# A change to a kernel

A Trainium2 kernel in raw Bass. Each change is traced through the code before it is run; then its result is given, and at the end why.

## The inputs

From the reference program:

~~~python
D_MODEL = 1024
BATCH = 1
SEQ = 1024
DEPTH = 2
DEC_BATCH = 8
DEC_SEQ = 16
PAST_LEN = 512
CHUNK = 64
EPS = 1e-6
N_AB = (DEPTH + 1) // 2
N_C = DEPTH // 2
DN_HEADS = 8
DN_DK = 64
DN_DV = 64
CONV_W = 4
DN_QKV = DN_HEADS * (2 * DN_DK + DN_DV)
GLA_HEADS = 8
GLA_DK = 32
GLA_DV = 64
GLA_RANK = 16
GLA_NORMALIZER = 16.0
AB_SIZES = (DN_HEADS * DN_DK, DN_HEADS * DN_DK, DN_HEADS * DN_DV,
            DN_HEADS, DN_HEADS, DN_HEADS * DN_DV,
            GLA_HEADS * GLA_DK, GLA_HEADS * GLA_DK, GLA_HEADS * GLA_DV,
            GLA_RANK, GLA_HEADS * GLA_DV)
AB_IN = sum(AB_SIZES)
AB_MIX = DN_HEADS * DN_DV + GLA_HEADS * GLA_DV
C_HEADS = 16
C_HD = 64
C_BAND_CHUNKS = 8
C_PAST = C_BAND_CHUNKS * CHUNK
C_BAND = C_PAST + CHUNK
MAX_REL = 128
D_FF = ((8 * D_MODEL // 3 + 255) // 256) * 256
kernel_name = 'hybrid_streaming_gdn_gla_chunkattn_step'
~~~

The reference program's inputs, by name, type and shape:

~~~text
x_prompt: float32 [1, 1024, 1024]
x_sample: float32 [8, 16, 1024]
state_dn_conv: float32 [1, 8, 3, 1536]
state_dn: float32 [1, 8, 8, 64, 64]
state_gla: float32 [1, 8, 8, 32, 64]
cache_c_k: float32 [1, 8, 512, 16, 64]
cache_c_v: float32 [1, 8, 512, 16, 64]
ab_norm: float32 [1, 1024]
ab_w_in: float32 [1, 1024, 3616]
dn_conv_w: float32 [1, 4, 1536]
dn_a_log: float32 [1, 8]
dn_dt_bias: float32 [1, 8]
dn_out_norm: float32 [1, 64]
gla_gk_w2: float32 [1, 16, 256]
gla_gk_b: float32 [1, 256]
gla_out_norm: float32 [1, 64]
ab_w_out: float32 [1, 1024, 1024]
c_norm: float32 [1, 1024]
c_w_qkv: float32 [1, 1024, 3072]
c_rel_bias: float32 [1, 16, 257]
c_w_out: float32 [1, 1024, 1024]
ffn_norm: float32 [2, 1024]
ffn_w_gu: float32 [2, 1024, 5632]
ffn_w_down: float32 [2, 2816, 1024]
final_norm: float32 [1024]
~~~

## The kernel

This version passes the check below. Parts that the changes do not touch are left out, as marked.

~~~python
from contextlib import ExitStack, contextmanager
import numpy as np
import concourse.bass as bass
from concourse import mybir
F32 = mybir.dt.float32
F32R = mybir.dt.float32r
U8 = mybir.dt.uint8
ALU = mybir.AluOpType
ACT = mybir.ActivationFunctionType
AX_X = mybir.AxisListType.X
ds = bass.ds
P = 128
D = 1024
KT = D // P
LP, BS, LS = 1024, 8, 16
T = LP + BS * LS
NT = T // P
NPT = LP // P
G, GN = 3, T // 3
# ... lines 20 to 75 left out
class Env:
    def __init__(self, nc, dram):
        self.nc, self.d = nc, dram
        self.top = ExitStack()
        self.scr = {}
        self.times = {}
# ... lines 82 to 85 left out
        before = self.nc.snapshot_sems()
# ... lines 87 to 103 left out
        return tuple(self.sb(ctx, f"{name}_{part}", [P, KT, T], F32R) for part in ("high", "low"))
    def keep_warm(self, count, bank=7):
        for _ in range(count):
            self.nc.tensor.matmul(self.PS[:, bank, :], self.ident, self.cf[:, 0:512], start=True, stop=True)
    def dram(self, name, shape, kind="Internal"):
        self.scr[name] = self.nc.dram_tensor(f"{name}_dram", shape, F32, kind=kind).ap()
        return self.scr[name]
class Part:
    def __init__(self, sync, gpsimd, tensor, scalar, vector, credits):
        self.sync, self.gpsimd, self.tensor, self.scalar, self.vector = sync, gpsimd, tensor, scalar, vector
        self.credits = credits
# ... lines 115 to 147 left out
def load_norm(e, hT, wraw, ws):
    nc, d, PS, xT, ident = e.nc, e.d, e.PS, e.xT, e.ident
# ... lines 150 to 158 left out
    TPG = GN // P
    SETS, ROOM = 3, 7
    row, rt = e.mix_row, e.mix_by_token
    with e.stage() as ctx:
# ... lines 163 to 169 left out
        x_in = [e.sem(ctx, f"x_in{t}") for t in range(NT)]
        w_in = [e.sem(ctx, f"w_conv_in{s}") for s in range(2)]
        (consts, rec_in, gains_in, gains_turned, gains_kept, masks_kept, eps_set, squared, rooted, inverted, spread, row_kept,
         turned, kept_first, kept_second, x_gained, high, low, saved, w_high, w_low) = e.sem(
# ... lines 174 to 187 left out
        def _(sp):
            def load(t):
                sp.dma_start(tok[:, t % ROOM], xp[tile(t)] if t < NPT else xs).then_inc(x_in[t], 16)
            def save(a, b):
# ... lines 192 to 194 left out
                sp.dma_start(saved_x[:, :, c], xT[:, :, c]).then_inc(saved, 16)
# ... lines 196 to 213 left out
        def _(pe):
# ... lines 215 to 226 left out
            for t in range(NT):
                pe.wait_ge(x_in[t], 16)
# ... lines 229 to 243 left out
        def _(act):
            def square(t):
                act.wait_ge(x_in[t], 16)
# ... lines 247 to 249 left out
                if t % TPG == TPG - 1:
# ... lines 251 to 253 left out
                    nc.scalar.activation(rt[:, c], ss[:, c], ACT.Sqrt, scale=1.0 / D, bias=eps[:, 0:1]).then_inc(rooted, 1)
            def keep_row(j):
                act.wait_ge(spread, j + 1)
                nc.scalar.copy(row[:, j * GN:(j + 1) * GN], row_bank(j)).then_inc(row_kept, 1)
            square(0)
            square(1)
            for t in range(NT):
                act.wait_ge(turned, 2 * t + 1)
                nc.scalar.copy(xT[:, 0:4, tile(t)], half(t, 0)).then_inc(kept_first, 1)
# ... lines 263 to 265 left out
                nc.scalar.copy(hi[:, :, tile(t)], gained[:, t % 2]).then_inc(high, 1)
# ... lines 267 to 270 left out
        def _(dve):
            def low_part(t):
                dve.wait_ge(high, t + 1)
                nc.vector.tensor_tensor(lo[:, :, tile(t)], gained[:, t % 2], hi[:, :, tile(t)], ALU.subtract).then_inc(low, 1)
# ... lines 275 to 278 left out
            for t in range(NT):
                dve.wait_ge(turned, 2 * t + 2)
                nc.vector.tensor_copy(xT[:, 4:8, tile(t)], half(t, 1)).then_inc(kept_second, 1)
                if t >= 2:
                    dve.wait_ge(low, t - 1)
# ... lines 284 to 297 left out
        def _(pool):
            pool.wait_ge(x_in[TPG], 16)
            for s in range(2):
                pool.dma_start(wraw[:, s], wv[:, :, s * P:(s + 1) * P]).then_inc(w_in[s], 16)
            for s in range(2):
# ... lines 303 to 305 left out
                nc.gpsimd.tensor_tensor(ws[:, s, 1], wraw[:, s], ws[:, s, 0], ALU.subtract).then_inc(w_low, 1)
def product_split(nc, PS, banks, w, src, kts, between=None):
# ... lines 308 to 317 left out
def split_tile(e, pool, i, s, raw, ws, w_in, mm, high, split, ahead=0):
# ... lines 319 to 322 left out
    e.nc.gpsimd.tensor_copy(ws[:, s, 0], raw[:, s]).then_inc(high, 1)
    pool.wait_ge(high, n + 1)
# ... lines 325 to 330 left out
class Normed:
    def __init__(self, e, ctx, gain, hT):
        at = list(e.gain_of).index(gain) * KT
        self.e, self.nc, self.PS, self.xT = e, e.nc, e.PS, e.xT
        self.gain, self.hT = e.gains[:, at:at + KT], hT
        self.row, self.by_token = e.norm_row, e.norm_by_token
        self.eps = e.sb(ctx, "norm_eps", [P, 1])
        (self.eps_set, self.summed, self.rooted, self.inverted, self.spread, self.kept, self.high, self.low) = e.sem(
            ctx, "norm_eps_set", "norm_summed", "norm_rooted", "norm_inverted", "norm_spread", "norm_row_kept", "hT_high",
            "hT_low")
    def bank(self, j):
        return self.PS[:, 7 - j % 2, 0:GN]
    def sums(self, pe):
        for t in range(NT):
            m = self.nc.tensor.matmul(self.PS[:, 6, t:t + 1], self.row[:, t * P:(t + 1) * P], self.e.ones[:, 0:1],
                                      start=True, stop=True)
        m.then_inc(self.summed, 1)
# ... lines 348 to 356 left out
    def high_part(self, act, k):
        self.nc.scalar.activation(self.hT[0][:, k], self.xT[:, k], ACT.Copy, scale=self.gain[:, k:k + 1]).then_inc(self.high, 1)
    def high_piece(self, act, j, k):
        c = slice(j * GN, (j + 1) * GN)
        self.nc.scalar.activation(self.hT[0][:, k, c], self.xT[:, k, c], ACT.Copy, scale=self.gain[:, k:k + 1]).then_inc(self.high, 1)
    def root(self, act):
        act.wait_ge(self.eps_set, 1)
        act.wait_ge(self.summed, 1)
        self.nc.scalar.activation(self.by_token[:], self.PS[:, 6, 0:NT], ACT.Sqrt, scale=1.0 / D, bias=self.eps[:, 0:1]
                                  ).then_inc(self.rooted, 1)
    def keep_group(self, act, j):
        act.wait_ge(self.spread, j + 1)
        self.nc.scalar.copy(self.row[:, j * GN:(j + 1) * GN], self.bank(j)).then_inc(self.kept, 1)
    def set_eps(self, dve):
        self.nc.vector.memset(self.eps[:], EPS).then_inc(self.eps_set, 1)
    def low_part(self, dve, k):
        dve.wait_ge(self.high, k + 1)
        self.nc.vector.scalar_tensor_tensor(out=self.hT[1][:, k], in0=self.xT[:, k], scalar=self.gain[:, k:k + 1],
                                            in1=self.hT[0][:, k], op0=ALU.mult, op1=ALU.subtract).then_inc(self.low, 1)
    def low_piece(self, dve, j, k):
        c = slice(j * GN, (j + 1) * GN)
        dve.wait_ge(self.high, j * KT + k + 1)
        self.nc.vector.scalar_tensor_tensor(out=self.hT[1][:, k, c], in0=self.xT[:, k, c], scalar=self.gain[:, k:k + 1],
                                            in1=self.hT[0][:, k, c], op0=ALU.mult, op1=ALU.subtract).then_inc(self.low, 1)
# ... lines 381 to 383 left out
def ffn(e, ctx, w_gu, w_down, hT, norm, raw, w, room, wd, act_t, seam=None, follow=None):
    nc, d, PS, xT, ident = e.nc, e.d, e.PS, e.xT, e.ident
    wv = w_gu.rearrange("(k p) n -> p k n", p=P)
    final = follow is None
    TPG = GN // P
    ahead = int(seam is not None)
# ... lines 390 to 412 left out
    def group(j):
        return slice(j * GN, (j + 1) * GN)
# ... lines 415 to 446 left out
    def gpsimd(pool):
# ... lines 448 to 465 left out
        def split_next(n):
# ... lines 467 to 470 left out
            p.tensor_tensor(w[:, n, 1], raw[:, n], w[:, n, 0], ALU.subtract).then_inc(follow.w_low, 1)
# ... lines 472 to 476 left out
        def add_square_piece(j, n):
# ... lines 478 to 480 left out
            p.tensor_tensor(row[:, group(j)], row[:, group(j)], part[:, n % 2], ALU.add).then_inc(sq_added, 1)
# ... lines 482 to 499 left out
    def tensor(pe):
        def gate_up(i, f, first=False):
            for s, banks in enumerate((A, B)):
# ... lines 503 to 509 left out
                def weights(k):
                    if first and s == 0:
                        pe.wait_ge(norm.low, k + 1)
# ... lines 513 to 517 left out
        def first_gate():
            pe.wait_ge(gu_split, 1)
            for j in range(G):
                seam.wait_group(pe, j)
                for k in range(KT):
                    pe.wait_ge(norm.low, j * KT + k + 1)
# ... lines 524 to 608 left out
    def scalar(act):
# ... lines 610 to 625 left out
        def square(n):
# ... lines 627 to 631 left out
            nc.scalar.activation(row[:] if n == 0 else squares[n % 2], xT[:, n], ACT.Square).then_inc(x_squared, 1)
        def square_piece(j, n):
# ... lines 634 to 637 left out
            nc.scalar.activation(part[:, n % 2] if n else row[:, group(j)], x, ACT.Square).then_inc(x_squared, 1)
# ... lines 639 to 672 left out
    def vector(dve):
# ... lines 674 to 682 left out
        def activation(i, f, between=None):
            dve.wait_ge(gu_mm, i * 4 + f * 2 + 3)
            dve.wait_ge(act_lo, i * 2 + f + 1)
            nc.vector.tensor_tensor(groups(sg), groups(row[:]), PS[:, A:A + G, 0:GN], ALU.mult).then_inc(gate_scaled, 1)
# ... lines 687 to 690 left out
            nc.vector.tensor_tensor(groups(sg), groups(sg), PS[:, B:B + G, 0:GN], ALU.mult).then_inc(multiplied, 1)
# ... lines 692 to 695 left out
        def add_piece(j, n):
            dve.wait_ge(down_mm, DOWN0 + j * KT + n + 1)
            x = xT[:, n, group(j)]
            nc.vector.tensor_tensor(x, x, PS[:, (j * KT + n) % BANKS, 0:GN], ALU.add).then_inc(x_added, 1)
# ... lines 700 to 763 left out
class Follow:
    def __init__(self, norm, view, w_high, w_low, load):
        self.norm, self.view, self.w_high, self.w_low, self.load = norm, view, w_high, w_low, load
        self.wait_bank = self.wait_squares = self.wait_room = None
class Seam:
    def __init__(self, gu_split, hi_done, wait_group, wait_squares, wait_last):
        self.gu_split, self.hi_done = gu_split, hi_done
        self.wait_group, self.wait_squares, self.wait_last = wait_group, wait_squares, wait_last
def project_add(e, ctx, w, src, pair, ws, raw, sq, next_view, next_raw, norm):
    nc, PS, xT, row = e.nc, e.PS, e.xT, e.norm_row
    wv = w.rearrange("(k p) n -> p k n", p=P)
    hi, lo = pair
    in0, in1, high, split, src_high, src_low, mm, mm_part, added, squared, sq_added, gu_split, hi_done = e.sem(
# ... lines 777 to 802 left out
    def tensor(pe):
        def multiply(i, s, first=False):
            pe.wait_ge(split, i * 2 + s + 1)
            pe.wait_ge(added, i * 2 + s + 1)
# ... lines 807 to 811 left out
        def multiply_last():
            pe.wait_ge(split, KT)
            pe.wait_ge(added, KT)
# ... lines 815 to 833 left out
    def scalar(act):
# ... lines 835 to 837 left out
        for n in range(LAST):
            act.wait_ge(added, n + 3)
            if n > 2:
                act.wait_ge(sq_added, n - 2)
            nc.scalar.activation(sq[:, n % 2] if n else row[:], xT[:, n], ACT.Square).then_inc(squared, 1)
        act.wait_ge(sq_added, KT - 3)
        for j in range(G):
# ... lines 845 to 847 left out
            act.wait_ge(added, KT + 2 + j)
            c = slice(j * GN, (j + 1) * GN)
            nc.scalar.activation(sq[:, 1, c], xT[:, LAST, c], ACT.Square).then_inc(squared, 1)
            for k in range(3, KT):
                norm.high_piece(act, j, k)
    def vector(dve):
# ... lines 854 to 862 left out
        for n in range(LAST):
            dve.wait_ge(mm, n + 3)
            b = 3 * (n % 2)
            nc.vector.tensor_tensor(groups(xT[:, n]), groups(xT[:, n]), PS[:, b:b + G, 0:GN], ALU.add).then_inc(added, 1)
# ... lines 867 to 869 left out
        for j in range(G):
            wait_product(dve, j)
            x = xT[:, LAST, j * GN:(j + 1) * GN]
            nc.vector.tensor_tensor(x, x, PS[:, 3 + j, 0:GN], ALU.add).then_inc(added, 1)
# ... lines 874 to 886 left out
    def dve_credits(dve):
        dve.sem_inc(added, 2)
    def wait_group(pe, j):
        pe.wait_ge(added, KT + 1)
    def wait_squares(pe):
        pe.wait_ge(sq_added, KT - 2 + G)
    def wait_last(pe):
        pe.wait_ge(added, KT + 1 + G)
# ... lines 895 to 897 left out
def conv_projection(e, ctx, hT, wraw, ws, rest_raw):
    nc, d, PS, ident = e.nc, e.d, e.PS, e.ident
# ... lines 900 to 915 left out
    (state_in, state_turned, state_kept, w0, w1, mm, raw_ready, state_put, conv_step, conv_done, gathered, silu_done,
     turned, tok_ready, squared, ss_done, stored0, stored1, rows_out, new_turned, new_kept, pad, w_high, w_low) = e.sem(
# ... lines 918 to 940 left out
    def gpsimd(pool):
        pool.sem_inc(squared, 2)
        pool.sem_inc(w_high, 2)
        pool.sem_inc(w_low, 2)
        def square(i, s):
# ... lines 946 to 960 left out
        def split(i, s, more=True):
            split_tile(e, pool, i, s, wraw, ws, w_in, mm, w_high, w_low, 1)
            if more:
                pool.wait_ge(w_low, i * 2 + s + 1)
# ... lines 965 to 984 left out
    def tensor(pe):
# ... lines 986 to 1004 left out
        def multiply(i, s, between=None):
            pe.wait_ge(w_low, i * 2 + s + 1)
# ... lines 1007 to 1059 left out
    def vector(dve):
# ... lines 1061 to 1066 left out
        def keep_raw(i, s):
# ... lines 1068 to 1072 left out
            nc.vector.tensor_tensor(raws[:, s, :, o:], PS[:, b + 2, LP - 2 * GN:GN].rearrange("p (b l) -> p b l", b=BS),
                                    row[:, LP:T].rearrange("p (b l) -> p b l", b=BS), ALU.mult).then_inc(raw_ready, 1)
# ... lines 1075 to 1102 left out
        def sums(i, s):
            n = i * 2 + s
            dve.wait_ge(squared, n + 3)
            nc.vector.reduce_sum(e.ss[:, :, ds(n * 2, 2)], sq[:, s].rearrange("p (t h c) -> p t h c", t=NT, h=2),
                                 AX_X).then_inc(ss_done, 1)
# ... lines 1108 to 1138 left out
    done = ConvDone(weights_read, weights_in, misc_read, sums_done, turned_kept, misc_ready, rows_stored)
    return Part(sync, gpsimd, tensor, scalar, vector,
                dict(gpsimd=nothing, tensor=nothing, scalar=nothing, vector=nothing)), done
class ConvDone:
    def __init__(self, weights_read, weights_in, misc_read, sums_done, turned_kept, misc_ready, rows_stored):
        self.weights_read, self.weights_in, self.misc_read, self.sums_done = weights_read, weights_in, misc_read, sums_done
        self.turned_kept, self.misc_ready, self.rows_stored = turned_kept, misc_ready, rows_stored
def rest_projection(e, ctx, hT, raw, out, ws_first, base, done):
    nc, d, PS, ident, misc = e.nc, e.d, e.PS, e.ident, e.misc
# ... lines 1148 to 1164 left out
    w_high, w_low, mm, copied = e.sem(ctx, "w_high", "w_low", "rest_mm", "rest_copied")
# ... lines 1166 to 1185 left out
    def gpsimd(pool):
        def load(b, h):
            k = slice(h * KH, (h + 1) * KH)
            pool.dma_start(raw[:, h], wv[:, k, COLS[b]:COLS[b] + 512]).then_inc(w_in[h], 16)
        for b in range(4):
            for q in range(4):
# ... lines 1192 to 1196 left out
                if b == 0 and q == 0:
                    done.weights_in(pool)
                    done.weights_read(pool)
                if b == 0 and q == 2:
                    done.misc_read(pool)
                    done.sums_done(pool)
                if b == 1 and q == 0:
                    done.turned_kept(pool)
                    done.rows_stored(pool)
# ... lines 1206 to 1208 left out
                nc.gpsimd.tensor_tensor(piece(b, 1, q), src, piece(b, 0, q), ALU.subtract).then_inc(w_low, 1)
                if b < 3 and q % 2:
                    pool.wait_ge(w_low, n + 1)
                    load(b + 1, h)
    def sync(sp):
        done.sums_done(sp)
        done.rows_stored(sp)
# ... lines 1216 to 1224 left out
    def tensor(pe):
        def row_tile(b, t, k):
            n = b * NT + t
            c = slice(t * P, (t + 1) * P)
# ... lines 1229 to 1233 left out
        def token_products():
            done.misc_ready(pe)
# ... lines 1236 to 1245 left out
        done.turned_kept(pe)
        for q in range(4):
            pe.wait_ge(w_low, q + 1)
# ... lines 1249 to 1252 left out
        for b in range(4):
            for t in range(3 if b == 0 else 0, NT):
                pe.wait_ge(copied, b * NT + t - 2)
                for k in range(KT):
                    if t == 0 and k % 2 == 0:
                        pe.wait_ge(w_low, b * 4 + k // 2 + 1)
# ... lines 1259 to 1295 left out
    def vector(dve):
        done.sums_done(dve)
        nc.vector.memset(eps[:], EPS).then_inc(eps_set, 1)
        done.rows_stored(dve)
# ... lines 1300 to 1330 left out
class Tally:
    def __init__(self, sem, per):
        self.sem, self.per = sem, per
    def wait(self, eng, k, n=None):
        if k >= 0:
            eng.wait_ge(self.sem, k * self.per + (self.per if n is None else n))
def recurrences(e, ctx, at_, ahead):
    nc, d, PS, ident, c = e.nc, e.d, e.PS, e.ident, e.const
    qkv, rest = e.scr["qkv"], e.scr["rest"]
# ... lines 1340 to 1400 left out
    S = sb("dn_state", [P, H // 2, 2, DK])
# ... lines 1402 to 1452 left out
    def blocks(b0, rows=slice(0, P), w=Q):
        return PS[rows, b0, 0:H * w].rearrange("p (h t) -> p h t", h=H)
    def quad(b):
        return slice(Q * b, Q * b + Q)
    def of_parity(ap, x):
        return ap.rearrange("p m (q y l) -> p m q y l", y=2, l=LS)[:, :, :, x]
    def dn_rows(h):
        return slice(DK * (h % 2), DK * (h % 2) + DK), h // 2
    def gla_rows(h):
        return slice(GK * (h % 4), GK * (h % 4) + GK), h // 4
# ... lines 1463 to 1473 left out
    def each(turn):
        for n in range(-1, NT + 1):
            turn(n if 0 <= n < NT else None, n + 1 if n + 1 < NT else None, n - 1 if n >= 1 else None)
    def sync(sp):
        def load(k):
            t = order[k]
            r = slice(t * P, (t + 1) * P)
# ... lines 1481 to 1508 left out
        def store_keys(x):
            i, b = divmod(x, BS // 2)
            sp.wait_ge(keys_kept, x + 1)
            sp.dma_start(e.scr["kT"][i][:, 2 * b:2 * b + 2], keys(x).rearrange("p (b r) -> p b r", b=2)
                         ).then_inc(keys_out[x % 3], 16)
        def store_rows(s):
            o_ready.wait(sp, s)
            go_kept.wait(sp, s)
            sp.dma_start(e.scr["o"][order[s] * P:(order[s] + 1) * P], ob[:, s % 2]).then_inc(o_out[s % 2], 16)
        def turn(i, n, s):
            if i == NT - 1:
# ... lines 1520 to 1524 left out
                ahead.load_rows(sp, 0)
                ahead.load_rows(sp, 1)
                ahead.load_gains(sp)
                for x in units(i):
                    store_keys(x)
                    if x + 3 < NU:
                        load_keys(x + 3)
                    if x == units(i)[3]:
# ... lines 1533 to 1542 stand in the diff
                load(n + 1)
            c_ = i if i is not None else -1
            for x in units(c_):
                store_keys(x)
            if s != NT - 1:
                for x in units(c_ + 1)[:3]:
                    load_keys(x)
# ... lines 1550 to 1552 left out
                         .rearrange("b p v -> p b v")).then_inc(states_in, 16)
        for m in range(2):
            sp.dma_start(GSs[:, m], d["state_gla"][0].rearrange("b h k v -> b (h k) v")[:, m * P:(m + 1) * P]
                         .rearrange("b p v -> p b v")).then_inc(states_in, 16)
        each(turn)
        s_added.wait(sp, NT - 1)
        gs_added.wait(sp, NT - 1)
# ... lines 1560 to 1565 stand in the diff
    def gpsimd(pool):
        tt_ = nc.gpsimd.tensor_tensor
        def spread(k):
            upto = c("upto_s" if sample(k) else "upto_p")
            g = col(e.gdn, k)
            dec_sum.wait(pool, k - 1)
# ... lines 1572 to 1626 left out
        def turn(i, n, s):
# ... lines 1628 to 1635 left out
        each(turn)
    def tensor(pe):
# ... lines 1638 to 1673 left out
        def gram(k, moving, done):
# ... lines 1675 to 1677 left out
            x.then_inc(done.sem, 1)
# ... lines 1679 to 1734 left out
        def z_half(k):
            t64_ready.wait(pe, k)
            l32_put.wait(pe, k)
            for h in range(H):
                x = mm(blocks(0, slice(64, P), 64)[:, h], bt[0:64, k % 2, h, 64:P], tt64[:, h], start=True, stop=True)
            x.then_inc(z64_mm.sem, 1)
        def du_half(k):
            z64_kept.wait(pe, k)
            diag_put.wait(pe, k)
            for h in range(H):
                x = mm(blocks(0, slice(0, 64), 64)[:, h], z64[64:P, h], u[64:P, k % 2, h, 64:P], start=True, stop=True)
            x.then_inc(du64_mm.sem, 1)
        def pairs(k, r):
# ... lines 1748 to 1758 left out
            for x, j in enumerate(jobs):
                for m in range(2):
                    for h in range(4):
                        rows = slice(GK * h, GK * h + GK)
# ... lines 1763 to 1779 left out
        def sample_reads(src, states, nrows, bank, first=False):
            tiles_ = P // nrows
            for x in range(2):
                for m in range(H // tiles_):
                    for b in range(B):
                        for r in range(tiles_):
                            rows = slice(nrows * r, nrows * r + nrows)
                            y = mm(PS[quad(b), bank + r, m * DK:(m + 1) * DK], src[rows, x, m, quad(b)],
                                   states[rows, m, 2 * b + x], start=(first and x == 0 and m == 0), stop=(x == 1),
# ... lines 1789 to 1929 left out
        def turn(i, n, s):
# ... lines 1931 to 2003 left out
    def scalar(act):
# ... lines 2005 to 2016 left out
        def keep_z_half(k):
            z64_mm.wait(act, k)
            du64_mm.wait(act, k - 1)
            copy(z64[64:P], blocks(0, slice(64, P), 64)).then_inc(z64_kept.sem, 1)
# ... lines 2021 to 2112 left out
        def last_turn(i, s):
# ... lines 2114 to 2117 left out
            ahead.square(act, 0)
# ... lines 2119 to 2121 left out
            ahead.root(act, 0)
# ... lines 2123 to 2125 left out
            ahead.square(act, 1)
# ... lines 2127 to 2129 left out
            ahead.root(act, 1)
# ... lines 2131 to 2134 left out
            ahead.high(act, 0)
            ahead.square(act, 2)
            ahead.root(act, 2)
            keep_w(i)
            ahead.high(act, 1)
        def turn(i, n, s):
# ... lines 2141 to 2153 left out
            if s == NT - 1:
                ahead.weight(act, 0)
                ahead.high(act, 2)
# ... lines 2157 to 2181 left out
        each(turn)
    def vector(dve):
# ... lines 2184 to 2219 left out
        def merge64(k):
            du64_mm.wait(dve, k)
            v.tensor_copy(u[0:64, k % 2, :, 64:P], blocks(0, slice(0, 64), 64)).then_inc(u_done.sem, 1)
# ... lines 2223 to 2304 left out
        def add_state(k):
            s_mm.wait(dve, k)
            sd_ready.wait(dve, k)
            for h in range(2):
                r = slice(h * DK, (h + 1) * DK)
                x = tt_(S[r, :, h], Sd[r, :, h], PS[r, 6, :].rearrange("p (m h v) -> p m h v", m=4, h=2)[:, :, h], ALU.add)
            x.then_inc(s_added.sem, 1)
        def add_gla_state(k):
            gst_mm.wait(dve, k)
            gsd_ready.wait(dve, k)
            for h in range(4):
                r = slice(h * GK, (h + 1) * GK)
# ... lines 2317 to 2339 left out
        def last_turn(i, s):
# ... lines 2341 to 2345 left out
            ahead.sums(dve, 0)
            put_level(i, 3)
            output(s)
            ahead.gate(dve, 0)
            put_level(i, 4)
            ahead.sums(dve, 1)
# ... lines 2352 to 2354 left out
            ahead.gate(dve, 1)
            place(i, 1)
            merge64(i)
            ahead.low(dve, 0)
            place(i, 2)
            ahead.sums(dve, 2)
            place(i, 3)
            ahead.gate(dve, 2)
        def turn(i, n, s):
# ... lines 2364 to 2369 left out
            if s == NT - 1:
                ahead.low(dve, 1)
# ... lines 2372 to 2378 left out
            if s is not None:
# ... lines 2380 to 2382 left out
                if s == NT - 1:
                    ahead.low(dve, 2)
# ... lines 2385 to 2405 left out
        each(turn)
# ... lines 2407 to 2411 left out
    def read(eng):
        gst_mm.wait(eng, NT - 1)
    def banks_read(eng):
        for x in (go_kept, o_ready, s_added, gs_added):
            x.wait(eng, NT - 1)
# ... lines 2417 to 2420 left out
        for s in range(3):
            eng.wait_ge(keys_out[s], 16 * len(range(s, NU, 3)))
    ahead.done = Done(rows_stored, read, banks_read, stored)
    return Part(sync, gpsimd, tensor, scalar, vector,
                dict(gpsimd=nothing, tensor=nothing, scalar=nothing, vector=nothing))
class Done:
# ... lines 2427 to 2434 stand in the diff
def mixer_out(e, ctx, hT, at_):
    nc, d, PS, ident, xT = e.nc, e.d, e.PS, e.ident, e.xT
    NH, WIDTH, TPG = 2 * H, 2 * H * DK, GN // P
    hi, lo = [x[:].rearrange("p k t -> p (k t)").rearrange("p (g k t) -> p g k t", g=G, k=KT) for x in hT]
    wv = d["ab_w_out"][0].rearrange("(k p) n -> p k n", p=P)
    w_hi = [e.at("w_mix_high", [P, KT, P], at_["w_mix"][2 * n], F32R) for n in range(KT)]
    w_lo = [e.at("w_mix_low", [P, KT, P], at_["w_mix"][2 * n + 1], F32R) for n in range(KT)]
    rows = e.at("mix_rows", [P, 2, WIDTH], at_["mix_rows"])
    gate = e.at("gate_rows", [P, 2, WIDTH], at_["gate_rows"])
    sq = e.at("o_sq", [P, WIDTH], at_["o_sq"])
    part = e.at("x_sq", [P, 2, GN], at_["x_sq"])
    gain = e.at("head_gains", [P, 2], at_["head_gains"])
    ss = e.at("o_ss", [P, 2, NH], at_["o_ss"])
    eps = e.at("o_eps", [P, 1], at_["o_eps"])
    o_in, gate_in = e.sem(ctx, "o_in0", "o_in1"), e.sem(ctx, "gate_in0", "gate_in1")
    w_in = [e.sem(ctx, f"w_in{n}") for n in range(KT)]
    x_in = [e.sem(ctx, f"x_in{n}") for n in range(KT)]
    (gain_in, eps_set, squared, summed, rooted, inverted, normed, gated, turned, high, low, w_high, w_low,
     mm, added, x_squared, sq_added) = e.sem(
# ... lines 2454 to 2460 stand in the diff
        return slice(j * GN, (j + 1) * GN)
    def tiles(j):
        return range(j * TPG, (j + 1) * TPG)
    def turned_bank(t, h):
        return PS[:, 1 + h if t < TPG else 4 + t % 2 * 2 + h, :].rearrange("p (k t) -> p k t", k=4)
    def oT_half(part_, t, h):
# ... lines 2467 to 2473 stand in the diff
            sp.wait_ge(turned, 2 * (t - 1))
        sp.dma_start(rows[:, t % 2], e.scr["o"][t * P:(t + 1) * P]).then_inc(o_in[t % 2], 16)
        if t >= 2:
            sp.wait_ge(gated, t - 1)
        sp.dma_start(gate[:, t % 2], e.scr["rest"][t * P:(t + 1) * P, 0:2].rearrange("t g c -> t (g c)")
                     ).then_inc(gate_in[t % 2], 16)
    def load_gains(sp):
# ... lines 2481 to 2489 stand in the diff
            ahead.done.banks_read(pe)
        for h in range(2):
            if 0 < t < TPG:
                pe.wait_ge(low, (t - 1) * 2 + h + 1)
            elif t >= TPG + 2:
                pe.wait_ge(low, (t - 2) * 2 + h + 1)
# ... lines 2496 to 2498 left out
    def weight(act, n):
        act.wait_ge(w_in[n], 16)
        if n >= 6:
            ahead.done.read(act)
        nc.scalar.copy(w_hi[n][:], w_raw[:, n]).then_inc(w_high, 1)
    def square_o(act, t):
        act.wait_ge(o_in[t % 2], 16 * (t // 2 + 1))
        if t:
            act.wait_ge(summed, t)
        nc.scalar.activation(sq[:], rows[:, t % 2], ACT.Square).then_inc(squared, 1)
    def root(act, t):
        act.wait_ge(eps_set, 1)
        act.wait_ge(summed, t + 1)
        nc.scalar.activation(ss[:, t % 2], ss[:, t % 2], ACT.Sqrt, scale=1.0 / DK, bias=eps[:, 0:1]).then_inc(rooted, 1)
    def high_part(act, t):
        if t == 0:
            act.wait_ge(gain_in, 16 * 4)
        if t == TPG:
            ahead.done.read(act)
            ahead.done.banks_read(act)
            ahead.done.stored(act)
        for h in range(2):
            act.wait_ge(turned, 2 * t + h + 1)
            nc.scalar.activation(oT_half(hi, t, h), turned_bank(t, h), ACT.Copy, scale=gain[:, h:h + 1]).then_inc(high, 1)
    def sums(dve, t):
        if t == 0:
            nc.vector.memset(eps[:], EPS).then_inc(eps_set, 1)
        dve.wait_ge(squared, t + 1)
        nc.vector.reduce_sum(ss[:, t % 2], heads(sq[:]), AX_X).then_inc(summed, 1)
    def norm_gate(dve, t):
        s = t % 2
        dve.wait_ge(rooted, t + 1)
        nc.vector.reciprocal(ss[:, s], ss[:, s]).then_inc(inverted, 1)
        dve.wait_ge(inverted, t + 1)
        o = heads(rows[:, s])
        nc.vector.tensor_tensor(o, o, bc(ss[:, s].rearrange("p (h o) -> p h o", o=1), (P, NH, DK)), ALU.mult
                                ).then_inc(normed, 1)
        dve.wait_ge(normed, t + 1)
        dve.wait_ge(gate_in[s], 16 * (t // 2 + 1))
        nc.vector.tensor_tensor(rows[:, s], rows[:, s], gate[:, s], ALU.mult).then_inc(gated, 1)
    def low_part(dve, t):
        for h in range(2):
            if t == 0:
                dve.wait_ge(gain_in, 16 * 4)
# ... lines 2543 to 2556 stand in the diff
        for n in range(KT):
            pool.wait_ge(w_high, n + 1)
            nc.gpsimd.tensor_tensor(w_lo[n][:], w_raw[:, n], w_hi[n][:], ALU.subtract).then_inc(w_low, 1)
    def tensor(pe):
        def product(j, n):
            if j == 0:
# ... lines 2563 to 2570 stand in the diff
                                         (lo if p == 1 else hi)[:, j, k], start=(k == 0 and p == 0),
                                         stop=(k == KT - 1 and p == 2))
            m.then_inc(mm, 1)
        for j in range(G):
            for n in range(KT):
# ... lines 2576 to 2582 stand in the diff
            if n == 0:
                out = e.norm_row[:, group(j)]
            else:
                if j or n >= 3:
                    act.wait_ge(sq_added, j * (KT - 1) + max(n - 2, 0))
                out = part[:, n % 2]
# ... lines 2589 to 2597 stand in the diff
                if j + 1 < G and n in (2, 4, 6):
                    high_part(act, tiles(j + 1)[n // 2 - 1])
    def vector(dve):
# ... lines 2601 to 2608 stand in the diff
            dve.wait_ge(x_squared, j * KT + n + 1)
            if n > 1:
# ... lines 2611 to 2627 stand in the diff
                        low_part(dve, t)
        add_square(G - 1, KT - 1)
    def nothing(eng):
        return None
    return Part(sync, gpsimd, tensor, scalar, vector,
                dict(gpsimd=nothing, tensor=nothing, scalar=nothing, vector=nothing)), ahead
def middle_places(x, row, high, low, rest, consts, decays):
# ... lines 2635 to 2644 left out
    stack(high, ("upto_g", 4096), ("decay", 4096), ("gla_states", 4096),
          ("k_decayed", 4096), ("v_beta", 4096), ("minus_wT", 2048), ("gla_q_exp", 3072), ("gla_k_decayed", 3072),
          ("dn_state", 2048), ("gla_state", 2048), ("states_decayed", 4096))
    stack(low, ("tile_qkv", 6144), ("tile_gla_qk", 2048), ("gla_k_exp", 1024), ("q_normed", 3072),
# ... lines 2649 to 2660 left out
def qkv_projection(e, ctx, hT, norm, wraw, ws, wv_first, cols):
    nc, d, PS, ident = e.nc, e.d, e.PS, e.ident
    wv = d["c_w_qkv"][0].rearrange("(k p) n -> p k n", p=P)
    qk, vr = e.scr["qk"], e.scr["v"]
# ... lines 2665 to 2669 left out
    w_high, w_low, w0, w1, mm, kept, turned, kcopied, st0, st1, kst0, kst1 = e.sem(
        ctx, "w_high", "w_low", "wqk_in0", "wqk_in1", "qk_mm", "qk_kept", "k_turned", "k_copied", "qk_stored0", "qk_stored1",
# ... lines 2672 to 2676 left out
    def load_v(pool, n):
        pool.dma_start(vraw[:, n % 2], wv[:, 2 * n:2 * n + 2, 2 * D:2 * D + 512]).then_inc(v_in[n], 16)
    def load(pool):
        for s in range(2):
            pool.wait_ge(w_low, s + 1)
# ... lines 2682 to 2684 left out
    follow = Follow(norm, wv, w_high, w_low, load)
    def gpsimd(pool):
        def split_v(n):
            k = slice(2 * n, 2 * n + 2)
# ... lines 2689 to 2695 left out
        with pool.Fori(1, NB // 2 - 1) as i:
            for s in range(2):
                split_tile(e, pool, i, s, wraw, ws, w_in, mm, w_high, w_low, 1)
                pool.wait_ge(w_low, i * 2 + s + 1)
# ... lines 2700 to 2702 left out
        for s in range(2):
            split_v(2 * s)
            split_v(2 * s + 1)
            split_tile(e, pool, NB // 2 - 1, s, wraw, ws, w_in, mm, w_high, w_low, 1)
# ... lines 2707 to 2723 left out
    def tensor(pe):
        def multiply(i, s, first=False, between=None):
            pe.wait_ge(w_low, i * 2 + s + 1)
            pe.wait_ge(kept, i * 2 + s + 1)
            def weights(k):
                if first:
                    pe.wait_ge(norm.low, k + 1)
                return ws[:, s, 0, k], ws[:, s, 1, k]
            product_split(nc, PS, 3 * s, weights, parts(hT), range(KT), between).then_inc(mm, 1)
        def turn(i, s):
# ... lines 2734 to 2740 left out
        def sums():
            follow.wait_squares(pe)
            norm.sums(pe)
# ... lines 2744 to 2747 left out
        multiply(0, 0, True, {6: sums})
# ... lines 2749 to 2754 left out
        with pe.Fori(0, NB // 4 - 1) as i:
            multiply(i + NB // 4, 1)
            turn(i, 0)
            multiply(i + NB // 4 + 1, 0)
            turn(i, 1)
        multiply(NB // 2 - 1, 1)
        turn(NB // 4 - 1, 0)
        turn(NB // 4 - 1, 1)
        pe.wait_ge(kcopied, 2 * (NB // 2) + 4)
        e.keep_warm(2)
    def scalar(act):
        norm.root(act)
# ... lines 2767 to 2775 left out
    def vector(dve):
# ... lines 2777 to 2779 left out
        with dve.Fori(0, NB // 4) as i:
            for s in range(2):
                dve.wait_ge(mm, i * 2 + s + 3)
                dve.wait_ge(stored[s], (i + 1) * 16)
                nc.vector.scalar_tensor_tensor(out=groups(cols[:, s]), in0=PS[:, 3 * s:3 * s + G, 0:GN],
                                               scalar=float(HD) ** -0.5, in1=r, op0=ALU.mult, op1=ALU.mult
                                               ).then_inc(kept, 1)
        with dve.Fori(0, NB // 4) as i:
            for s in range(2):
# ... lines 2789 to 2791 left out
                nc.vector.tensor_tensor(groups(cols[:, s]), r, PS[:, 3 * s:3 * s + G, 0:GN], ALU.mult
# ... lines 2793 to 2808 left out
def v_projection(e, hT, w_first, raw, w_tiles):
    nc, d, PS = e.nc, e.d, e.PS
# ... lines 2811 to 2813 left out
    with e.stage() as ctx:
# ... lines 2815 to 2820 left out
        in0, in1, w_high, w_low, mm, copied, s0, s1 = e.sem(
            ctx, "wv_in0", "wv_in1", "w_high", "w_low", "v_mm", "v_copied", "v_out0", "v_out1")
# ... lines 2823 to 2830 left out
        def _(pool):
            def load(n):
                pool.dma_start(raws[:, n % 2], wv[:, 2 * n:2 * n + 2, 2 * D + 512:3 * D]).then_inc(w_in[n % 2], 16)
            load(0)
            load(1)
            for n in range(KQ):
                k = slice(n % 2 * 2, n % 2 * 2 + 2)
# ... lines 2838 to 2841 left out
                nc.gpsimd.tensor_tensor(to[:, 1, k], raws[:, n % 2], to[:, 0, k], ALU.subtract).then_inc(w_low, 1)
                if n + 2 < KQ:
                    pool.wait_ge(w_low, n + 1)
# ... lines 2845 to 2850 left out
        def _(sp):
            sp.dma_start(ext[:, 127:RL], d["bias_falling"][0]).then_inc(b_in, 16)
            sp.wait_ge(b_ext, 1)
            sp.dma_start(e.scr["bias"], ext[:]).then_inc(b_out, 16)
            sp.wait_ge(b_out, 16)
            windows = bass.AP(e.scr["bias"].tensor, 127, [[RL, CH], [-1, P], [1, 2 * P]])
            sp.dma_start(e.scr["near"], windows).then_inc(windows_out, 16)
            for n, (j, t) in enumerate(order):
                c = slice(j * 512, (j + 1) * 512)
                sp.wait_ge(copied, n + 1)
                sp.dma_start(e.scr["v"][t * P:(t + 1) * P, c], out[:, n % 2]).then_inc(stored[n % 2], 16)
# ... lines 2862 to 2868 left out
        def _(pe):
            for n, (j, t) in enumerate(order):
                if n >= 4:
                    pe.wait_ge(copied, n - 3)
                for k in range(KT):
                    if j and t == 0 and k % 2 == 0:
                        pe.wait_ge(w_low, k // 2 + 1)
                    c = slice(t * P, (t + 1) * P)
# ... lines 2877 to 2890 left out
def attention(e, oT):
    nc, d, PS, ident, c = e.nc, e.d, e.PS, e.ident, e.const
# ... lines 2893 to 2924 left out
    with e.stage() as ctx:
        qh = e.sb(ctx, "q_pair", [P, 2, T])
        kh = e.sb(ctx, "k_pair", [P, 2, T])
# ... lines 2928 to 2959 left out
        def _(sp):
            for i in range(NPAIR):
# ... lines 2962 to 2964 left out
                sp.dma_start(qh[:, s], e.scr["qk"][i]).then_inc(qk_in[s], 16)
                sp.dma_start(kh[:, s], e.scr["qk"][i + NPAIR]).then_inc(qk_in[s], 16)
                for hp in range(2):
                    sp.dma_start(bias[:, s, hp, 3 * P:5 * P], e.scr["near"][i * 2 + hp]).then_inc(near_in[s], 16)
                sp.dma_start(vh[:, s], e.scr["v"].rearrange("(t p) c -> p t c", p=P)[:, :, i * P:(i + 1) * P]
                             ).then_inc(v_in[s], 16)
                sp.dma_start(kct[:, s], e.scr["kT"][i]).then_inc(kct_in[s], 16)
# ... lines 2972 to 2976 left out
                for hp in range(2):
                    for b in range(4):
                        r = 2 * LS * b + LS * hp
                        sp.dma_start(near[r:r + LS, s], e.scr["near"][i * 2 + hp][0:LS, 0:NS]).then_inc(rows_in[s], 16)
        @block.tensor
        def _(pe):
# ... lines 2983 to 3021 left out
            def turn(g):
# ... lines 3023 to 3236 left out
def build_program(nc, d, where, widths):
    e = Env(nc, d)
    with e.top as top:
# ... lines 3240 to 3243 left out
        e.PS = top.enter_context(nc.psum_tensor("PS", [P, 8, 512], F32))
# ... lines 3245 to 3264 left out
        with ExitStack() as ctx:
# ... lines 3266 to 3273 left out
                e.xT = e.sb(first, "xT", [P, KT, T])
# ... lines 3275 to 3279 left out
            with e.stage() as both:
                conv, done = conv_projection(e, both, hT, wraw, ws, rest_raw)
                together(e, both, conv, rest_projection(e, both, hT, rest_raw, rows, ws_half, base, done))
        spot = e.place()
        e.xT = e.sb(top, "xT", [P, KT, T])
# ... lines 3285 to 3288 left out
        with ExitStack() as ctx:
            high = e.place()
# ... lines 3291 to 3348 left out
~~~

## The check

Each version is built for the chip and then run in the instruction-level simulator with its race detector on. The run must end, and the outputs must be finite and agree with the reference within bounds. A version can fail by a data race, a semaphore race, a deadlock, NaN or inf, wrong values, a read of memory that it has not written, or a refusal by the build. The simulator fills memory that was never written with NaN and refuses most reads of bytes that still belong to an earlier tile.

## Change 1, to the kernel above

~~~diff
--- before.py
+++ after.py
@@ -1533,10 +1533,16 @@
                         store_rows(s)
                 ahead.load_rows(sp, 2)
                 wt_mm.wait(sp, i)
-                ahead.load_weights(sp)
+                ahead.load_weights(sp, 0, 4)
+                ahead.load_rows(sp, 3)
+                ahead.load_weights(sp, 4, 6)
+                ahead.load_x(sp, 0, 0)
+                ahead.load_weights(sp, 6, KT)
                 return
             if s is not None:
                 store_rows(s)
+            if s == NT - 1:
+                ahead.load_x(sp, 1, 0)
             if s == 1:
                 sample_states_out()
             if n is not None and n + 1 < NT:
@@ -1560,6 +1566,7 @@
         for h in range(2):
             r = slice(h * DK, (h + 1) * DK)
             sp.dma_start(d["dn_p"][0, 0].rearrange("(m h) k v -> h k m v", h=2)[h], S[r, :, h]).then_inc(states_out, 16)
+        ahead.load_x(sp, 2, 0)
         for h in range(4):
             r = slice(h * GK, (h + 1) * GK)
             sp.dma_start(d["gla_p"][0, 0].rearrange("(m h) k v -> h k m v", h=4)[h], GS[r, :, h]).then_inc(states_out, 16)
@@ -2427,8 +2434,8 @@
     def __init__(self, rows_stored, read, banks_read, stored):
         self.rows_stored, self.read, self.banks_read, self.stored = rows_stored, read, banks_read, stored
 class Ahead:
-    def __init__(self, load_rows, load_gains, load_weights, turn, square, root, high, weight, sums, gate, low):
-        self.load_rows, self.load_gains, self.load_weights = load_rows, load_gains, load_weights
+    def __init__(self, load_rows, load_gains, load_weights, load_x, turn, square, root, high, weight, sums, gate, low):
+        self.load_rows, self.load_gains, self.load_weights, self.load_x = load_rows, load_gains, load_weights, load_x
         self.turn, self.square, self.root, self.high, self.weight = turn, square, root, high, weight
         self.sums, self.gate, self.low = sums, gate, low
         self.done = None
@@ -2454,7 +2461,7 @@
         ctx, "head_gain_in", "o_eps_set", "o_squared", "o_summed", "o_rooted", "o_inverted", "o_normed",
         "o_gated", "o_turned", "oT_high", "oT_low", "w_high", "w_low", "out_mm", "out_added", "x_squared",
         "x_sq_added")
-    w_raw = xT[:].rearrange("p k t -> p (k t)")[:, 0:KT * D].rearrange("p (n k c) -> p n k c", n=KT, k=KT)
+    w_raw = xT[:].rearrange("p k t -> p (k t)")[:, D:D + KT * D].rearrange("p (n k c) -> p n k c", n=KT, k=KT)
     def heads(ap):
         return ap.rearrange("p (h v) -> p h v", v=DK)
     def group(j):
@@ -2467,7 +2474,7 @@
         c = t % TPG * P
         return part_[:, t // TPG, 4 * h:4 * h + 4, c:c + P]
     def product_bank(j, n):
-        return PS[:, (j * KT + n) % 3, 0:GN]
+        return PS[:, (j * KT + n) % 4, 0:GN]
     def load_rows(sp, t):
         ahead.done.rows_stored(sp, t)
         if t >= 2:
@@ -2481,9 +2488,14 @@
         for m, head_gain in enumerate((d["dn_out_norm"], d["gla_out_norm"])):
             for r in range(P // DK):
                 sp.dma_start(gain[r * DK:(r + 1) * DK, m:m + 1], head_gain.rearrange("n c -> c n")).then_inc(gain_in, 16)
-    def load_weights(sp):
-        for n in range(KT):
+    def load_weights(sp, first, end):
+        for n in range(first, end):
             sp.dma_start(w_raw[:, n], wv[:, :, n * P:(n + 1) * P]).then_inc(w_in[n], 16)
+    def load_x(sp, n, part_):
+        c = slice(GN, T) if part_ else group(0)
+        if n + part_:
+            sp.wait_ge(w_low, n + part_)
+        sp.dma_start(xT[:, n, c], e.scr["xT"][n * P:(n + 1) * P, c]).then_inc(x_in[n], 16)
     def turn(pe, t):
         pe.wait_ge(gated, t + 1)
         if t in (TPG, TPG + 1):
@@ -2543,14 +2555,15 @@
             dve.wait_ge(high, 2 * t + h + 1)
             nc.vector.scalar_tensor_tensor(out=oT_half(lo, t, h), in0=turned_bank(t, h), scalar=gain[:, h:h + 1],
                                            in1=oT_half(hi, t, h), op0=ALU.mult, op1=ALU.subtract).then_inc(low, 1)
-    ahead = Ahead(load_rows, load_gains, load_weights, turn, square_o, root, high_part, weight, sums, norm_gate, low_part)
+    ahead = Ahead(load_rows, load_gains, load_weights, load_x, turn, square_o, root, high_part, weight, sums, norm_gate, low_part)
     def sync(sp):
-        load_rows(sp, TPG)
         load_rows(sp, TPG + 1)
+        for n in range(3, KT):
+            load_x(sp, n, 0)
+        load_rows(sp, TPG + 2)
         for n in range(KT):
-            sp.wait_ge(w_low, min(n + 2, KT))
-            sp.dma_start(xT[:, n], e.scr["xT"][n * P:(n + 1) * P]).then_inc(x_in[n], 16)
-        for t in range(TPG + 2, NT):
+            load_x(sp, n, 1)
+        for t in range(TPG + 3, NT):
             load_rows(sp, t)
         ahead.done.stored(sp)
     def gpsimd(pool):
@@ -2563,8 +2576,10 @@
                 pe.wait_ge(w_low, n + 1)
             if n == 0:
                 pe.wait_ge(low, 2 * TPG * (j + 1))
-            if j * KT + n >= 3:
-                pe.wait_ge(added, j * KT + n - 2)
+            if j == 0 and n == 3:
+                ahead.done.banks_read(pe)
+            if j * KT + n >= 4:
+                pe.wait_ge(added, j * KT + n - 3)
             for k in range(KT):
                 for p in range(3):
                     m = nc.tensor.matmul(product_bank(j, n), w_lo[n][:, k] if p == 2 else w_hi[n][:, k],
@@ -2576,7 +2591,7 @@
                 product(j, n)
                 if j + 1 < G and n in (2, 4, 6):
                     turn(pe, tiles(j + 1)[n // 2 - 1])
-        e.keep_warm(2, 3)
+        e.keep_warm(2)
     def scalar(act):
         def square(j, n):
             act.wait_ge(added, j * KT + n + 1)
@@ -2589,9 +2604,12 @@
             nc.scalar.activation(out, xT[:, n, group(j)], ACT.Square).then_inc(x_squared, 1)
         for n in range(1, KT):
             weight(act, n)
+            if n == 4:
+                square_o(act, TPG)
+                root(act, TPG)
         for j in range(G):
             for n in range(KT):
-                if j + 1 < G and n in (1, 3, 5):
+                if j + 1 < G and n in (1, 3, 5) and (j or n > 1):
                     square_o(act, tiles(j + 1)[n // 2])
                     root(act, tiles(j + 1)[n // 2])
                 square(j, n)
@@ -2601,8 +2619,8 @@
         tt_ = nc.vector.tensor_tensor
         def add(j, n):
             dve.wait_ge(mm, j * KT + n + 1)
-            if j == 0:
-                dve.wait_ge(x_in[n], 16)
+            if j < 2:
+                dve.wait_ge(x_in[n], 16 * (j + 1))
             x = xT[:, n, group(j)]
             tt_(x, x, product_bank(j, n), ALU.add).then_inc(added, 1)
         def add_square(j, n):
@@ -2611,17 +2629,20 @@
                 dve.wait_ge(sq_added, j * (KT - 1) + n - 1)
             acc = e.norm_row[:, group(j)]
             tt_(acc, acc, part[:, n % 2], ALU.add).then_inc(sq_added, 1)
+        sums(dve, TPG)
+        norm_gate(dve, TPG)
         for j in range(G):
             for n in range(KT):
                 t = tiles(j + 1)[(n - 1) // 2] if j + 1 < G and 0 < n < 7 else None
-                if t is not None and n % 2:
+                made = t == TPG and n % 2
+                if t is not None and n % 2 and not made:
                     sums(dve, t)
                 add(j, n)
                 if n > 1:
                     add_square(j, n - 1)
                 if j and n == 0:
                     add_square(j - 1, KT - 1)
-                if t is not None:
+                if t is not None and not made:
                     if n % 2:
                         norm_gate(dve, t)
                     else:
~~~

### Trace

1. Hunks in the diff's order.
- Recurrence SP, last turn: weights are loaded as 0–3, 4–5 and 6–7, with `load_rows(sp, 3)` and `load_x(sp, 0, 0)` between them. `load_x(sp, 1, 0)` is added at `s == NT - 1`.
- Recurrence SP end: `load_x(sp, 2, 0)` between the dn_p and gla_p stores.
- `Ahead` gains `load_x`; the constructor call passes it in the same position.
- `w_raw` moves inside xT from flat columns 0:8192 to 1024:9216.
- `product_bank`: modulo 3 becomes modulo 4, so bank 3 is added.
- `load_weights(first, end)`. The new `load_x(n, part_)` writes xT[:, n, 0:384] or [384:1152], waits on w_low and increments x_in[n].
- Mixer SP: order is rows 4, x parts 0 for n = 3..7, rows 5, x parts 1 for n = 0..7, then rows 6 onward.
- PE: `banks_read` before product (0,3), `added` lag 4, keep_warm on bank 7.
- ACT: square_o/root of tile 3 move after weight(4).
- DVE: `x_in[n] >= 16*(j+1)` for j < 2; sums/norm_gate of tile 3 come first.

2. Row loading. `load_rows(sp, 3)` uses slot 1 of `rows`; it waits `turned, 2 * (t - 1)` = 4, so tiles 0 and 1 are turned, and `gated, t - 1` = 2 for the gate slot. The earlier readers of slot 1 (tile 1) are covered. Can SP block here for ever? ACT's last_turn runs `ahead.high(act, 1)`, which needs turned 4, so those increments belong to the same last turn. The PE lines are left out, but nothing printed makes them need a later SP action.

3. Early waits on w_low. `load_x(sp, 1, 0)` waits w_low >= 1, which the mixer's Pool loop increments after the recurrence's Pool part. After it, in turn s = 8, SP issues nothing more, and weights 0..7 are already issued. No cycle shows.

4. Moved tile 3 work. ACT: weights 1–4, then `square_o(act, 3)`, which waits o_in[1] >= 32 (rows 3 loaded) and summed 3. DVE: `sums(dve, TPG)` waits squared 4, then norm_gate. The old places are skipped once each: ACT at j = 0, n = 1 by `(j or n > 1)`, DVE by `made`, where t == 3 and n = 1. At n = 2, t is still 3, n % 2 is 0, so `made` is false and low_part(3) runs. At j = 1 the tiles are 6..8, never 3. Counts agree on both engines.

5. PSUM. Products 0,1,2,3 use banks 0,1,2,3, and product 4 reuses bank 0 after `added` >= 1, product 23 bank 3 after `added` >= 20, the twentieth product being index 19, also bank 3. Bank 3's first use waits `banks_read`. Turned tiles from 3 on use banks 4–7. keep_warm writes bank 7, last used by tile 7's second half; product (2,0) waited low >= 18, so its readers ended. That closes the banks.

6. The overlay. T = 1152, GN = 384, D = 1024. Flat columns: w_raw[m] = [1024(m+1), 1024(m+2)); x part 0 of n = [1152n, 1152n+384); part 1 = [1152n+384, 1152n+1152). Does `sp.wait_ge(w_low, n + part_)` cover the weight tiles each load overwrites?
- Part 0, n = 0: [0, 384), below w_raw; no wait needed.
- n = 1: [1152, 1536) hits w_raw[0]; needs 1, has 1.
- n = 2: [2304, 2688) hits w_raw[1]; needs 2, has 2.
- n = 3: [3456, 3840), needs 3. n = 4: [4608, 4992), needs 4. n = 5: [5760, 6144), ends exactly where w_raw[5] begins; needs 5.
- n = 6: [6912, 7296). w_raw[6] starts at 7168, so [7168, 7296) belongs to w_raw[6]. It needs 7 and has 6.
- n = 7: [8064, 8448). w_raw[7] starts at 8192; it needs 8 and has 7.
- Part 1: n = 0 ends at 1152, needs 1, has 1; n = 6 ends at 8064, needs 7, has 7; n = 7 ends at 9216, needs 8, has 8.

7. Does another line order load_x(6, 0) after the reads of w_raw[6]? The readers are `nc.scalar.copy(w_hi[n][:], w_raw[:, n])` on ACT and `nc.gpsimd.tensor_tensor(w_lo[n][:], w_raw[:, n], w_hi[n][:], ...)` on Pool, each at n = 6. Pool raises w_low once per tile, in order, and PE's `pe.wait_ge(w_low, n + 1)` for product n confirms the count starts at zero. So w_low >= 6 proves only tiles 0..5 read. SP's other waits before it are load_rows(4) (turned 6, gated 3) and the end-of-recurrence waits; none follows from weight tile 6 being split. ACT's weight(6) finishing is not implied either. The DMA write can land while Pool reads w_raw[6] and, one tile later, w_raw[7]. The old code waited `min(n + 2, KT)`, which covered its own layout.

8. Is the exposure real in time? Pool needs roughly two microseconds per 1024-column tile at the Trainium skill's two-input rate, so SP is likely to catch up with the loop and issue load_x(6, 0) as soon as the sixth tile is counted, just as Pool begins the seventh. Even otherwise the accesses have no ordering edge.

9. x_in[n]. Two DMAs of 16 now share it, and DVE's j = 0 wait is 16. SP issues part 1 without waiting for part 0 to land. The Trainium skill says that on DMA two in-flight transfers sharing one semaphore can fill a count before the first has landed. So `x_in[n] >= 16` may be met by a mix. This is a second fault, a semaphore one. Part 1 for n = 0 is issued only after load_x(7, 0), so it comes later on SP than the overlay conflict.

10. Weighing: the overlay conflict on w_raw[6] and w_raw[7] follows from fixed arithmetic and is reached first in SP's order; the shared x_in comes behind it. Whether the recurrence still holds columns 8192:9216 of xT is in lines left out. The forecast is a data race between the xT reload and the weight split.

Verdict before the run: it fails with a data race (chance of passing: 5 in 100).

### Result

The version failed with a data race.

~~~text
RaceCondition: Single-core race (core 0)
WRITE(xT_2) without proper synchronization with prior op READ(xT_2) which is Pool instruction #245, but this WRITE is only synchronized with Pool instructions through #244. The current op is SDMA packets on HWDGE queue of SP (qSPDynamicHW) engines 0,1,2,3,4,5,6,7,8,9,10,11,12,13,14,15 (#256 on engine 0).
Prior Instruction I-3469 :  PL TensorTensor wait:S[w_high_3]>=7 out=[dt.float32r@w_mix_low_7_2740_set:[[1024, 128], [1, 1024]]] in=[dt.float32@xT_2_set+7168:[[9216, 128], [1, 1024]], dt.float32r@w_mix_high_7_2732_set:[[1024, 128], [1, 1024]]] op=AluOpType.subtract  update:S[w_low_3]++1
Current Instruction I-3127 :  SP DMACopy wait:S[w_low_3]>=6 out=[dt.float32@xT_2_set+6912:[[9216, 128], [1, 384]]] in=[dt.float32@xT_dram_set+884736:[[1152, 128], [1, 384]]] queue=qSPDynamicHW mode=Copy oob_is_err=True cce_op=AluOpType.bypass single_packet=False ant_dge_precooked=True  update:S[x_in6_2]+=16
~~~

## Trying a fix

Steps 6 and 7 found it: `load_x(6, 0)` writes at `xT_2_set+6912` after `w_low_3` >= 6, while Pool #245 reads `w_raw[6]` at +7168. The wait must follow the written range. Step 9's shared `x_in[n]` needs part 0 landed before part 1 is issued.

~~~diff
--- before.py
+++ after.py
@@ -2495,5 +2495,7 @@
         c = slice(GN, T) if part_ else group(0)
         if n + part_:
-            sp.wait_ge(w_low, n + part_)
+            sp.wait_ge(w_low, (n * T + (T if part_ else GN) - 1) // D)
+        if part_:
+            sp.wait_ge(x_in[n], 16)
         sp.dma_start(xT[:, n, c], e.scr["xT"][n * P:(n + 1) * P, c]).then_inc(x_in[n], 16)
     def turn(pe, t):
~~~

The formula gives 1, 2, 3, 4, 5, 7, 8 for parts 0 of n = 1..7 and 1..8 for parts 1, so every overlaid weight tile is read first. The `x_in` wait orders part 1's increments after those counted by DVE's 16. Weight splitting needs none of these reloads, so no cycle shows, and no semaphore is added. The risk left is a hidden fault in unprinted placements or in the changed row order. Chance of passing: 82 in 100.

The patched version passed the check.

The pass confirms the patched version in the simulator; it was not run on a chip. The patch cures the overlay fault in `load_x(6, 0)` and, by the same formula, in `load_x(7, 0)`. The `sp.wait_ge(x_in[n], 16)` line was not tested alone, so its need is not proven by a run. It gives up the overlap of issuing part 1 before part 0 of that row has landed. The two-part reload and its order stay. The try said that part 0 must have landed before part 1 is issued. That is one safe order; issuing part 1 after DVE's wait for 16, or giving part 1 a semaphore of its own, would also keep its increments out of that count.

## Why change 1 failed

The rule is that a reload waits for the last weight tile its end column touches. It comes from the code's layout. Before the change, `min(n + 2, KT)` covered a whole row over `w_raw` at column 0, and each `x_in[n]` had one DMA.

The Trainium skill's architecture page calls unsynchronised access to the same memory by independent engines a real hazard, so a chip could split overwritten weights. No run shows how often it would.

The trace in hindsight. Step 6 decided it by its end columns, and step 7 then found no other ordering line; both hold. The result settles whether any unseen wait orders the pair: none does. Steps 2 and 10 touched left-out lines and said so; step 8's timing is an estimate that no run measured.

Step 9 named a second fault, part 1 sharing `x_in[n]` with part 0. In the patched version `sp.wait_ge(x_in[n], 16)` holds part 1 back until part 0 has landed, so its increments come after those that DVE's wait for 16 counts. No run reported that fault.

To carry over. When a buffer is overlaid at a new offset and its reload is cut into pieces, recompute for every piece the last old tile that its end column touches, and compare that with the count the piece waits for. Check also whether pieces in flight together share a DMA semaphore.
